# A change to a kernel

A Trainium2 kernel in Tile. Each change is traced through the code before it is run; then its result is given, and at the end why.

## The inputs

From the reference program:

~~~python
D_MODEL = 1024
BATCH = 1
SEQ = 256
DEPTH = 2
DEC_BATCH = 8
DEC_SEQ = 1
PAST_LEN = 256
PAGE_SIZE = 128
N_A_LAYERS = DEPTH // 2
N_B_LAYERS = DEPTH - N_A_LAYERS
S5_GROUP = 16
S5_GROUPS = D_MODEL // S5_GROUP
S5_STATE = 64
DT_MIN = 1e-3
DT_MAX = 1e-1
D_FF = 4 * D_MODEL
HEAD_DIM = 64
N_Q_HEADS = D_MODEL // HEAD_DIM
N_KV_HEADS = 4
Q_PER_KV = N_Q_HEADS // N_KV_HEADS
N_BRANCH = 3
CMP_BLOCK = 32
SEL_BLOCK = 64
N_SEL = 16
WINDOW = 512
CMP_HIDDEN = 4 * HEAD_DIM
Q_BLOCK = 64
ROPE_THETA = 10000.0
RMS_EPS = 1e-6
FORCE_SCORE = 1e3
kernel_name = 's5_nsa_yoco_decoder_step'
~~~

The reference program's inputs, by name, type and shape:

~~~text
x_prompt: float32 [1, 256, 1024]
x_sample: float32 [8, 1, 1024]
cache_cmp_kv: float32 [20, 128, 2, 4, 64]
cache_slc_kv: float32 [20, 128, 2, 4, 64]
cache_win_kv: float32 [8, 256, 2, 4, 64]
state_s5: float32 [1, 8, 64, 64, 2]
page_table: int32 [8, 2]
norm_mix: float32 [2, 1024]
norm_mlp: float32 [2, 1024]
w_up: float32 [2, 1024, 4096]
w_down: float32 [2, 4096, 1024]
s5_a_re: float32 [1, 64, 64]
s5_a_im: float32 [1, 64, 64]
s5_log_dt: float32 [1, 64]
s5_b_re: float32 [1, 64, 64, 16]
s5_b_im: float32 [1, 64, 64, 16]
s5_c_re: float32 [1, 64, 16, 64]
s5_c_im: float32 [1, 64, 16, 64]
s5_d: float32 [1, 1024]
s5_w_glu: float32 [1, 1024, 2048]
kv_norm: float32 [1024]
w_kv: float32 [1024, 1536]
k_norm: float32 [3, 64]
cmp_pos: float32 [2, 32, 64]
cmp_w1: float32 [2, 2048, 256]
cmp_w2: float32 [2, 256, 64]
nsa_w_in: float32 [1, 1024, 1072]
q_norm: float32 [1, 64]
nsa_w_o: float32 [1, 1024, 1024]
~~~

## The kernel

This version passes the check below. Parts that the changes do not touch are left out, as marked.

~~~python
import math
from contextlib import ExitStack
import numpy as np
import concourse.bass as bass
import concourse.tile as tile
from concourse import mybir
from concourse.masks import make_identity
NEG = -1e30
def _rope_tab(pos):
    f = np.power(np.float32(10000.0), -np.arange(32, dtype=np.float32) / np.float32(32)).astype(np.float32)
    a = np.asarray(pos, np.float32)[:, None] * f[None]
    c, s = np.cos(a), np.sin(a)
    return np.concatenate([c, c], 1), np.concatenate([-s, s], 1)
def shape_constants():
# ... lines 15 to 57 left out
    return np.ascontiguousarray(np.concatenate(list(d.values()), 1).astype(np.float32)), off
# ... lines 59 to 73 left out
NT = 264
# ... lines 75 to 79 left out
def exp_acc(nc, pool, out, x, shape):
    V = nc.vector
    t, k, r, q = (pool.tile(shape, F32, tag=f"ex{i}", name=f"ex{i}") for i in range(4))
    s2 = pool.tile(shape, I32, tag="ex4", name="ex4")
# ... lines 84 to 86 left out
    V.tensor_scalar(s2, t.bitcast(I32), 23, None, ALU.logical_shift_left)
# ... lines 88 to 92 left out
    V.scalar_tensor_tensor(out, q, 1.0, s2.bitcast(F32), ALU.add, ALU.mult)
def rsqrt_steps(nc, pool, out, v, shape, bufs=None):
    V = nc.vector
# ... lines 96 to 118 left out
F = dict(a=2, c=8, g=1, d=5, e=4)
def s5_stage(K, filler):
    nc, A, O = K.nc, K.A, K.O
    ident, ps = K.ident, K.ps
    V, S, G = nc.vector, nc.scalar, nc.gpsimd
# ... lines 124 to 126 left out
        return K.e8.tile(shape, dt, tag="e8", name=name)
# ... lines 128 to 233 left out
    pm = ps("tr")
# ... lines 235 to 237 left out
            for b in range(2):
                nc.tensor.matmul(pm[:, 0:73], sameT, sq[:, h, q, b], start=(h + q + b == 0), stop=(h + q + b == 9))
    E, ET, e3 = [None, None], [None, None], [None, None]
    for h in range(2):
        TT(Bl[:, h], Bl[:, h], gB[:, h].unsqueeze(1).to_broadcast([128, 2, 16, 16]), ALU.mult)
    def big(shape):
        n = int(np.prod(shape[1:]))
        return tp.tile([128, 2048], F32, tag="big", name="big")[:, 0:n]
    def powers_in(h):
        E[h] = e8([128, 2, 16, 4, 16], f"E{h}")
        e3[h] = p.tile([128, 2, 16, 16], F32, tag="e3", name="e3")
        cb = lambda x: x.unsqueeze(3).to_broadcast([128, 2, 16, 16])
        TT(e3[h], Bl[:, h], cb(ZR[:, h]), ALU.mult)
        w = big([128, 2, 16, 16]).rearrange("p (r s c) -> p r s c", r=2, c=16)
        TT(w, Bl[:, h, ::-1], cb(ZQ[:, h]), ALU.mult)
        TT(e3[h], e3[h], w, ALU.add)
        S.activation(E[h][:, :, :, 3], e3[h], AF.Copy)
        kb = lambda x: x[:, 1:4, h].unsqueeze(4).to_broadcast([128, 3, 2, 16, 16])
        o = E[h][:, :, :, 2::-1].rearrange("p r s t c -> p t r s c")
        TT(o, e3[h].unsqueeze(1).to_broadcast([128, 3, 2, 16, 16]), kb(PR), ALU.mult)
        w = big([128, 3, 2, 16, 16]).rearrange("p (k r s c) -> p k r s c", k=3, r=2, c=16)
        TT(w, e3[h][:, ::-1].unsqueeze(1).to_broadcast([128, 3, 2, 16, 16]), kb(CQ), ALU.mult)
        TT(o, o, w, ALU.add)
    def bbar_block(h):
        for b in range(2):
            hs = slice(64 * b, 64 * b + 64)
            S.activation(Bb[hs, :, :, 16 * b:16 * b + 16], e3[h][hs], AF.Copy)
    def transpose_in(h):
        ET[h] = e8([128, 8, 2, 128], f"ET{h}")
        ETf = ET[h].rearrange("p q r x -> p (q r) x")
        for i in range(0, 16, 4):
            pt = ps("tr")
            for j in range(4):
                q, ri = (i + j) // 2, (i + j) % 2
                nc.tensor.transpose(pt[:, 128 * j:128 * j + 128],
                                    E[h][:, ri, 2 * q:2 * q + 2].rearrange("p a t c -> p (a t c)"), ident)
            S.activation(ETf[:, i:i + 4], pt[:, 0:512].rearrange("p (n x) -> p n x", x=128), AF.Copy)
    St = [None, None]
    bu = p.tile([128, 2, 2, 16, 8], F32, tag="m2b", name="bu")
    def chunk_in(h):
        St[h] = e8([128, 2, 16, 73], f"St{h}")
        for ri in range(2):
# ... lines 280 to 286 stand in the diff
                    o = 146 * q + 73 * ri
                    for b in range(2):
                        for a in range(2):
                            nc.tensor.matmul(pt[a][64 * b:64 * b + 64, o:o + 73],
                                             ET[h][64 * a:64 * a + 64, qq, ri, 64 * b:64 * b + 64],
                                             U[64 * a:64 * a + 64, h, qq, b], start=True, stop=True)
            for a in range(2):
                pv_ = pt[a][:, 0:146 * n].rearrange("p (q r n) -> p r q n", r=2, n=73)
                sl = slice(2 * q0 + a, 2 * (q0 + n), 2)
                S.activation(St[h][:, :, sl, 8:73], pv_[:, :, :, 8:73], AF.Copy)
                S.activation(bu[:, h, :, sl], pv_[:, :, :, 0:8], AF.Copy)
    Fc = [None, None]
    def powers_out(h):
        Fc[h] = e8([128, 4, 2, 16, 16], f"Fc{h}")
        sh = [128, 4, 2, 16, 16]
        kb = lambda x: x[:, 1:5, h].unsqueeze(4).to_broadcast(sh)
        TT(Fc[h], Cl[:, h].unsqueeze(1).to_broadcast(sh), kb(PR), ALU.mult)
        w = big(sh).rearrange("p (k r s c) -> p k r s c", k=4, r=2, c=16)
        TT(w, Cl[:, h, ::-1].unsqueeze(1).to_broadcast(sh), kb(PQ), ALU.mult)
        TT(Fc[h], Fc[h], w, ALU.add)
    def expand(h):
        for b in range(2):
            hs = slice(64 * b, 64 * b + 64)
            S.activation(Fb[hs, :, :, :, 16 * b:16 * b + 16].rearrange("p k r s c -> p (k r s) c"),
                         Fc[h][hs].rearrange("p k r s c -> p (k r s) c"), AF.Copy)
    Kb = [None, None]
    dgn = sm.tile([128, 8], F32, name="dgn")
    dsk = sm.tile([128, 8, 16], F32, name="dsk")
    def kernels(h):
        Kb[h] = e8([128, 4, 4, 128], f"Kb{h}")
        zero(Kb[h].rearrange("p f d x -> p (f d x)"), 2048)
        pt = ps("mm")
        for f4 in range(4):
            o = 64 * f4
            for qd in range(4):
                sl = 4 * f4 + qd
                rows = slice(32 * qd, 32 * qd + 32)
                for ri in range(2):
                    nc.tensor.matmul(pt[rows, o + 16:o + 64], Bb[:, ri, sl], Fc[h][:, 0:3, ri, sl],
                                     start=(ri == 0), stop=(ri == 1))
                for ri in range(2):
                    nc.tensor.matmul(pt[rows, o:o + 16], Bb[:, ri, sl], Cl[:, h, ri, sl], start=(ri == 0), stop=False)
# ... lines 329 to 376 left out
    def conv(ft, py):
        for d in range(4):
            nc.tensor.matmul(py[:, 8 + 64 * d if d else 0:NT], Kb[ft // 4][:, ft % 4, d],
                             xh[:, ft, 8 if d else 0:NT - 64 * d], start=(d == 0), stop=False)
    def from_states(ft, py, eng):
        for t in range(4):
            for ri in range(2):
                for qd in range(4):
                    sl = 4 * (ft % 4) + qd
                    c0 = 8 if t else 0
                    nc.tensor.matmul(py[32 * qd:32 * qd + 32, c0 + 64 * t:72 + 64 * t], Fb[:, t, ri, sl],
                                     St[ft // 4][:, ri, sl, c0:72], start=False, stop=(t == 3 and ri == 1))
        ge = tp.tile([128, NT], F32, tag="ge", name="ge", bufs=2)
        S.activation(ge, py[:, 0:NT], AF.Gelu_apprx_tanh)
        S.activation(yh[0][:, ft], ge, AF.Copy)
        eng.tensor_tensor(yl[0][:, ft], ge, yh[0][:, ft].bitcast(F32), ALU.subtract)
# ... lines 393 to 408 left out
    chunk_in(1)
    pr = ps("tr")
    for t in range(4):
        lhs = etau[:, t:t + 1].to_broadcast([128, 128])
        for o, c, n in ((0, 16, 56), (56, 9, 7), (63, 72, 1)):
            nc.tensor.matmul(pr[:, 8 + 64 * t + o:8 + 64 * t + o + n], lhs, rB[:, c:c + n], start=True, stop=True)
        if t == 3:
            nc.tensor.matmul(pr[:, 0:8], lhs, rB[:, 0:8], start=True, stop=True)
    rb = sm.tile([128, NT], F32, name="rb")
    S.activation(rb, pr[:, 0:NT], AF.Copy)
    powers_out(0)
    TT(dgn, K.vec[:, 0:8], K.vec[:, 40:48], ALU.mult)
    TT(dsk, selq.unsqueeze(1).to_broadcast([128, 8, 16]), dgn.unsqueeze(2).to_broadcast([128, 8, 16]), ALU.mult)
    expand(0)
    scan_tables()
    kernels(0)
    bbar_block(1)
    xh = e8([128, 8, NT], "xhat")
    def xhat(h):
        f = slice(4 * h, 4 * h + 4)
        TT(xh[:, f], xp[:, f], rb.unsqueeze(1).to_broadcast([128, 4, NT]), ALU.mult)
    up(0)
    xhat(0)
    carry(0)
    filler(F["c"])
    yh[0], yl[0] = e8([128, 8, NT], "gh", F32R), e8([128, 8, NT], "gl", F32R)
    down(0, 0, 16)
    powers_out(1)
    filler(F["g"])
    pys = {}
    for ft in range(3):
        pys[ft] = ps("mm")
        conv(ft, pys[ft])
    for ft in range(4):
        if ft == 3:
            pys[ft] = ps("mm")
            conv(ft, pys[ft])
        from_states(ft, pys[ft], G)
    xhat(1)
    expand(1)
    kernels(1)
    up(1)
# ... lines 451 to 457 stand in the diff
        down(1, 8 * i, 8)
        for ft in (4 + 2 * i, 5 + 2 * i):
            from_states(ft, pys[ft], V)
    sn = p.tile([128, 2, 2, 16, 8], F32, tag="e3", name="sn")
    fin = sm.tile([128, 2, 2, 16], F32, name="fin")
    fw = sm.tile([128, 2, 16], F32, name="fw")
    for h in range(2):
        b_ = tp.tile([128, 2, 16, 8], F32, tag="sb", name="sb", bufs=1)
        m = lambda t: t[:, 1, h].unsqueeze(3).to_broadcast([128, 2, 16, 8])
        G.tensor_tensor(sn[:, h], st[:, h], m(PR), ALU.mult)
        G.tensor_tensor(b_, st[:, h, ::-1], m(PQ), ALU.mult)
        G.tensor_tensor(sn[:, h], sn[:, h], b_, ALU.add)
        G.tensor_tensor(sn[:, h, 0], sn[:, h, 0], bu[:, h, 0], ALU.add)
        G.tensor_tensor(sn[:, h, 1], sn[:, h, 1], bu[:, h, 1], ALU.subtract)
        c = St[h][:, :, :, 71]
        G.tensor_tensor(fin[:, h], c, SR[:, 1, h], ALU.mult)
        G.tensor_tensor(fw, c[:, ::-1], SQ[:, 1, h], ALU.mult)
        G.tensor_tensor(fin[:, h], fin[:, h], fw, ALU.add)
        G.tensor_tensor(fin[:, h], fin[:, h], St[h][:, :, :, 72], ALU.add)
        G.tensor_scalar(fin[:, h, 1], fin[:, h, 1], -1.0, None, ALU.mult)
    nc.sync.dma_start(O["s5_sample"], sn)
    nc.sync.dma_start(O["s5_prompt"], fin)
    filler(1000)
    return yh[0], yl[0]
def wload(K, src):
    raw = K.wr.tile([128, 8, 128], F32, tag="raw", name="raw")
    K.nc.sync.dma_start(raw, src)
    return raw
def wsplit(K, raw, n=8, parts=None):
    nc = K.nc
    for c in range(0, n, 4):
        h = K.wh.tile([128, 4, 128], F32R, tag="wh", name="wh")
        l = K.wh.tile([128, 4, 128], F32R, tag="wl", name="wl")
        for cols, src in parts or [(slice(0, 128), raw)]:
            nc.scalar.activation(h[:, :, cols], src[:, c:c + 4], AF.Copy)
            nc.vector.tensor_tensor(l[:, :, cols], src[:, c:c + 4], h[:, :, cols].bitcast(F32), ALU.subtract)
        for k in range(4):
            yield c + k, h[:, k], l[:, k]
def mm3(nc, out, wh, wl, xh, xl, start, stop):
    nc.tensor.matmul(out, wh, xh, start=start, stop=False)
    nc.tensor.matmul(out, wh, xl, start=False, stop=False)
    nc.tensor.matmul(out, wl, xh, start=False, stop=stop)
def split_x(K, src, h, l, g=None):
# ... lines 501 to 507 left out
class Norm:
    def __init__(self, K):
        self.K = K
# ... lines 511 to 513 left out
        nc, K = self.K.nc, self.K
# ... lines 515 to 521 left out
    def meansq(self):
        nc, K = self.K.nc, self.K
        pt = K.ps("tr")
# ... lines 525 to 528 left out
def glu(K, gh, gl, xp, x, on_tile):
    nc = K.nc
    wv = K.A["s5_w_glu"]
    for m in range(8):
        pts = []
        for i in (1, 0):
            raw = wload(K, wv[i, m])
            pt = K.ps("mm")
            pts.append(pt)
# ... lines 538 to 543 left out
        nc.vector.tensor_tensor(z, pts[1][:, 0:NT], sg, ALU.mult)
# ... lines 545 to 549 left out
def mlp(K, layer, xh, xl, norm, x, on_tile, side):
# ... lines 551 to 554 left out
    for m in range(32):
        raw = wload(K, wu[m])
        pt = K.ps("mm")
# ... lines 558 to 568 left out
    for m in range(8):
        pt = K.ps("mm")
# ... lines 571 to 583 left out
PO = 'po'
NEG = -1e30
NPOOL = 20
def e8(K, shape, name, dt=F32):
    return K.e8.tile(shape, dt, tag="e8", name=name)
# ... lines 589 to 591 left out
    K.w2 = c.tile([128, 4, 64], F32, name="w2")
    nc.scalar.dma_start(K.w2, K.A["cmp_w2"].rearrange("(x p) e -> p x e", p=128))
    K.gk = c.tile([128, 4, 64], F32, name="gk")
    nc.scalar.dma_start(K.gk.rearrange("p a d -> p (a d)"), K.A["gains"].broadcast_to((128, 256)))
def comp_setup(K):
# ... lines 597 to 599 left out
    K.ccT = c.tile([128, 2, 64], F32, name="ccT")
    rope_tables(K, K.ccT[:, 0], K.ccT[:, 1], K.cst("ccC"), K.cst("ccS"), 0)
    K.bias = c.tile([128, 4], F32, name="cbias")
    K.vcs = c.tile([128, 2, 64], F32, name="vcs")
    K.kcT = c.tile([128, 2, 64], F32, name="kcT")
# ... lines 605 to 609 left out
    G.tensor_tensor(T2[:, 32:64], s[:, 32:64], g[:, 0:32], ALU.mult)
def comp_norm(K, pool, out, src, n):
    nc, V = K.nc, K.nc.vector
    sq = pool.tile([n, 64], F32, tag="cn", name="csq", bufs=3)
    ss = pool.tile([n, 1], F32, tag="cs1", name="css", bufs=2)
    nc.scalar.activation(sq, src, AF.Square, accum_out=ss)
    V.tensor_scalar(ss, ss, 1.0 / 64, EPS, ALU.mult, ALU.add)
    ri = pool.tile([n, 1], F32, tag="cs1", name="cri", bufs=2)
    rsqrt_bits(nc, pool, ri, ss, [n, 1])
    y = pool.tile([n, 64], F32, tag="cn", name="cy", bufs=3)
    t = pool.tile([n, 64], F32, tag="cn", name="ct", bufs=3)
    V.tensor_tensor(y, src, K.ccT[0:n, 0], ALU.mult)
    V.tensor_tensor(t.rearrange("p (a b) -> p a b", a=2), src.rearrange("p (a b) -> p a b", a=2)[:, ::-1],
                    K.ccT[0:n, 1].rearrange("p (a b) -> p a b", a=2), ALU.mult)
    V.tensor_tensor(y, y, t, ALU.add)
    V.tensor_scalar(out, y, ri[:, 0:1], None, ALU.mult)
def sample_compress(K):
    nc = K.nc
    S, V, G = nc.scalar, nc.vector, nc.gpsimd
    pt = K.cp.tile([1, 16], I32, name="ptab")
    nc.sync.dma_start(pt, K.A["page_table"])
    K.pages = [nc.sync.value_load(pt[0:1, i:i + 1], min_val=0, max_val=NPOOL - 1) for i in range(16)]
    w1v = K.A["cmp_w1"]
    def load(s, hf):
        blk = K.fil.tile([128, 17, 8, 16], F32, tag="blk", name="blk", bufs=2)
        f = lambda t: t.rearrange("p l x -> p (l x)")
        for pg in range(16):
            nc.sync.dma_start(f(blk[:, pg]), K.A["cache_cmp"][s, hf, bass.ds(K.pages[pg], 1)].rearrange("o p x -> (o p) x"))
        nc.sync.dma_start(f(blk[:, 16]), K.A["cmp_pos"][s, hf])
        return blk
    def load_w(s, lc):
        w = K.wr.tile([128, 4, 256], F32, tag="raw", name="w1")
        nc.sync.dma_start(w, w1v[s][:, 4 * lc:4 * lc + 4])
        return w
    order = [(s, hf) for s in range(2) for hf in range(2)]
    blk = {o: load(*o) for o in order[:2]}
    comp_loads(K)
    yield
    comp_setup(K)
    yield
    w = {}
    for s in range(2):
# ... lines 652 to 658 stand in the diff
                    ll = 4 * lc + l
                    nc.tensor.matmul(pts[hf][:, 0:272], w[s, lc][:, l, 128 * hf:128 * hf + 128], blk[s, lc // 2][:, :, ll % 8],
                                     start=(ll == 0), stop=(ll == 15))
                if l == 1:
                    yield
            if s == 0 and lc % 2:
                blk[1, lc // 2] = load(1, lc // 2)
            yield
        if s == 0:
            K.chid = e8(K, [128, 2, 2, 256], "chid")
        for hf in range(2):
            bi = K.bias[:, 2 * s + hf:2 * s + hf + 1]
            S.activation(bi, pts[hf][:, 256:257], AF.Copy)
            S.activation(K.chid[:, s, hf], pts[hf][:, 0:256], AF.Gelu_apprx_tanh, bias=bi)
def comp_tail(K):
    nc = K.nc
    for bh in range(2):
        pc = K.ps("fl")
        for s in range(2):
            for hf in range(2):
                nc.tensor.matmul(pc[:, 64 * s:64 * s + 64], K.chid[:, s, hf, 128 * bh:128 * bh + 128],
                                 K.w2[:, 2 * s + hf], start=(hf == 0), stop=(hf == 1))
        nc.vector.tensor_copy(K.vcs[:, bh], pc[:, 64:128])
        kc = K.ld.tile([128, 64], F32, tag="cn", name="kc", bufs=3)
        comp_norm(K, K.ld, kc, pc[:, 0:64], 128)
        pk = K.ps("fl")
        nc.tensor.transpose(pk[0:64, 0:128], kc, K.ident)
        for g in range(4):
            nc.scalar.activation(K.kcT[64 * (g % 2):64 * (g % 2) + 64, g // 2, 32 * bh:32 * bh + 32],
                         pk[0:64, 0:128].rearrange("d (x g) -> d g x", g=4)[:, g], AF.Copy)
        yield
def sample_keys(K):
    nc = K.nc
    S, V, G = nc.scalar, nc.vector, nc.gpsimd
    yield from comp_tail(K)
    K.KTs = [e8(K, [128, 2, 2, 522], f"KTs{i}") for i in range(4)]
    for b in range(8):
        kt = K.KTs[b // 2][:, b % 2]
        G.tensor_copy(kt[:, :, 0:8], K.kcT[:, :, 8 * b:8 * b + 8])
        for pg in range(2):
            nc.sync.dma_start(kt[:, :, 8 + 128 * pg:136 + 128 * pg], K.A["slc_kT"][bass.ds(K.pages[2 * b + pg], 1)]
                              .rearrange("o p g t -> (o p) g t"))
# ... lines 701 to 704 left out
    K.gvec = K.tb.tile([128, 4], F32, name="gvec")
    nc.scalar.dma_start(K.gvec, K.A["gain_cols"])
    nc.vector.tensor_scalar(K.gvec[:, 3:4], K.gvec[:, 3:4], 0.125, None, ALU.mult)
    K.triR = K.tb.tile([128, 128], F32R, name="triR")
    nc.vector.tensor_copy(K.triR, K.cst("tri"))
    K.identR = K.tb.tile([128, 128], F32R, name="identR")
    nc.vector.tensor_copy(K.identR, K.ident)
    K.T = {}
# ... lines 713 to 717 left out
        K.T[nm] = (t1, t2)
def kv_setup(K):
    at = K.at
    K.sK = at.tile([128, 12, 8], F32, name="sK")
    K.KTp = at.tile([128, 2, 2, 256], F32, name="KTp")
    K.Vp = at.tile([128, 2, 2, 256], F32, name="Vp")
    K.vnew = at.tile([8, 2, 256], F32, name="vnew")
    K.Qbd = at.tile([128, 8, 2, 32], F32, name="Qbd")
    K.nc.gpsimd.memset(K.Qbd, 0.0)
    K.kv, K.done = {}, {}
def token_scales(K, norm):
    nc, V = K.nc, K.nc.vector
    at, ak = K.at, K.ak
    vx = norm.meansq()
    pt = K.ps("tr")
# ... lines 733 to 739 left out
    K.rt = at.tile([128, 3], F32, name="rt")
    rsqrt_bits(nc, ak, K.rt, vt, [128, 3])
    K.et = at.tile([128, 2], F32, name="et")
    V.tensor_scalar(K.et, vt[:, 0:2], EPS, None, ALU.mult)
    K.es = at.tile([128, 8], F32, name="es")
    V.tensor_scalar(K.es, vx[:, 0:8], EPS, None, ALU.mult)
    pr = K.ps("tr")
# ... lines 747 to 750 left out
    K.rstd = at.tile([128, NT], F32, name="rstd")
    nc.scalar.activation(K.rstd, pr[:, 0:NT], AF.Copy)
def kv_dense(K, br, xh, xl, queue, side):
# ... lines 754 to 756 left out
    for j in range(4):
        raw = wload(K, wv[4 * br + j])
        pt = K.ps("mm")
# ... lines 760 to 762 left out
        K.done[br] = j + 1
        if br > 0 and j == 1:
            queue.append(kv_post(K, br))
# ... lines 766 to 770 left out
    pt = K.ps(tag)
# ... lines 772 to 777 left out
    pt = K.ps(tag)
# ... lines 779 to 783 left out
def kv_post(K, br):
    nc = K.nc
    S, V, G = nc.scalar, nc.vector, nc.gpsimd
# ... lines 787 to 792 left out
    pk = token_major(K, "tr", kv[:, 0:2])
# ... lines 794 to 796 left out
    feature_major(K, "tr", K.KTp[:, :, br - 1], tm[:, :, 0:256])
    while K.done[br] < 4:
        yield
    pv = token_major(K, "tr", kv[:, 2:4])
# ... lines 801 to 805 left out
    ps8 = K.ps("tr")
# ... lines 807 to 812 left out
    S, V, G = nc.scalar, nc.vector, nc.gpsimd
# ... lines 814 to 842 left out
    K.w1p = [e8(K, [128, 2, 4, 256], f"w1p{i}") for i in range(2)]
    for lc in range(4):
        K.nc.sync.dma_start(K.w1p[lc // 2][:, lc % 2], w1v[0][:, 4 * lc:4 * lc + 4])
def prompt_compress(K):
    nc = K.nc
    S, V, G = nc.scalar, nc.vector, nc.gpsimd
# ... lines 849 to 851 left out
    K.blkP = ak.tile([128, 2, 16, 32], F32, tag="QT", name="blkP", bufs=1)
# ... lines 853 to 856 left out
        pt = K.ps(PO)
# ... lines 858 to 876 left out
    pc = K.ps(PO)
    for s in range(2):
        for hf in range(2):
            nc.tensor.matmul(pc[0:32, 64 * s:64 * s + 64], hid[:, s, hf], K.w2[:, 2 * s + hf],
                             start=(hf == 0), stop=(hf == 1))
    vc = ak.tile([32, 64], F32, name="vcp")
    V.tensor_copy(vc, pc[0:32, 64:128])
    kc = ak.tile([32, 64], F32, tag="cn", name="kcp", bufs=3)
    comp_norm(K, ak, kc, pc[0:32, 0:64], 32)
    yield
    K.kcb = at.tile([128, 2, 16], F32, name="kcb")
# ... lines 888 to 897 left out
    K.vcm = at.tile([64, 2, 8, 64], F32, name="vcm")
# ... lines 899 to 902 left out
def gates(K, xh, xl):
    nc = K.nc
    S, V, G = nc.scalar, nc.vector, nc.gpsimd
# ... lines 906 to 908 left out
    pt = K.ps("mm")
# ... lines 910 to 915 left out
    K.gp = at.tile([128, 2, 16, 3], F32, name="gp")
    pg = K.ps("tr")
# ... lines 918 to 920 left out
    K.gs = at.tile([128, 2, 3], F32, name="gs")
    pg = K.ps("tr")
    for bh in range(2):
        lt = ak.tile([48, 4, 32], F32, tag="pct", name="glt", bufs=1)
        V.tensor_tensor(lt, g[:, 4 * bh:4 * bh + 4].unsqueeze(2).to_broadcast([48, 4, 32]),
                        K.cst("maskH")[0:48].unsqueeze(1).to_broadcast([48, 4, 32]), ALU.mult)
        nc.tensor.matmul(pg[:, 4 * bh:4 * bh + 3], lt.rearrange("p b h -> p (b h)"), K.cst("sel3")[0:48],
                         start=True, stop=True)
    S.activation(K.gs, pg[:, 0:8].rearrange("p (b x) -> p b x", b=2)[:, :, 0:3], AF.Copy)
def q_dense(K, xh, xl, gp, queue):
    nc = K.nc
    S, V, G = nc.scalar, nc.vector, nc.gpsimd
    wv = K.A["w_q"][gp]
    for rp in range(2):
        for r in range(2):
            raw = wload(K, wv[2 * rp + r])
            pt = K.ps("mm")
# ... lines 938 to 940 left out
            if r == 1:
                G.tensor_copy(K.sK[:, 4 + 4 * gp + 2 * rp:6 + 4 * gp + 2 * rp], K.qr[gp][:, 2 * rp:2 * rp + 2, 0:8])
                queue.append(q_post(K, gp, rp))
            yield
def q_post(K, gp, rp):
    tag = "mm" if gp else "tr"
# ... lines 947 to 952 left out
def prompt_attn(K, oh, ol, side):
    nc = K.nc
    S, V, G = nc.scalar, nc.vector, nc.gpsimd
    aa = K.aa
    pcts = {}
    def cmp_branch(gp):
        cS = aa.tile([128, 2, 8, 8], F32, tag="cS", name="cS", bufs=1)
        pcs = K.ps('po' if gp else PO)
        for qt in range(2):
            for r in range(4):
                o = 64 * qt + 16 * r
                nc.tensor.matmul(pcs[:, o:o + 16], K.QT[:, 4 * gp + r, 128 * qt:128 * qt + 128], K.kcb[:, gp],
                                 start=True, stop=True)
        V.tensor_tensor(cS, pcs[:, 0:128].rearrange("p (q h n) -> p q h n", q=2, h=8),
                        K.cst("cmask").rearrange("p (q n) -> p q n", q=2).unsqueeze(2).to_broadcast([128, 2, 8, 8]),
                        ALU.add)
        m = aa.tile([128, 2, 8], F32, tag="cm", name="cm", bufs=2)
        V.tensor_reduce(m, cS, AX.X, ALU.max)
        V.scalar_tensor_tensor(m, m, -1e29, m, ALU.is_gt, ALU.mult)
        V.tensor_tensor(cS, cS, m.unsqueeze(3).to_broadcast([128, 2, 8, 8]), ALU.subtract)
        S.activation(cS, cS, AF.Exp)
        dn = aa.tile([128, 2, 8], F32, tag="cd", name="cd", bufs=2)
        V.tensor_reduce(dn, cS, AX.X, ALU.add)
        V.tensor_scalar(dn, dn, 1e-30, None, ALU.max)
        V.reciprocal(dn, dn)
        gv = K.gp[:, :, 8 * gp:8 * gp + 8, 0].rearrange("p q (g r) -> p q r g", g=2)
        for qt in range(2):
            V.tensor_tensor(dn[:, qt].rearrange("p (r g) -> p r g", g=2), dn[:, qt].rearrange("p (r g) -> p r g", g=2),
                            gv[:, qt], ALU.mult)
        V.tensor_tensor(cS, cS, dn.unsqueeze(3).to_broadcast([128, 2, 8, 8]), ALU.mult)
        pt = K.ps('po' if gp else PO)
        for qt in range(2):
            nc.tensor.transpose(pt[0:64, 128 * qt:128 * qt + 128], cS[:, qt].rearrange("p h n -> p (h n)"), K.ident)
        pcts[gp] = aa.tile([64, 256], F32, tag="pct", name="pct", bufs=2)
        S.activation(pcts[gp], pt[0:64, 0:256], AF.Copy)
    def scores(gp, rp, u):
        pair = K.ps("s2")
        banks = [pair[:, 0:512], pair[:, 512:1024]]
# ... lines 991 to 1007 left out
    def softmax(gp, rp, u, banks):
# ... lines 1009 to 1011 left out
        for g2 in range(2):
# ... lines 1013 to 1017 left out
            V.tensor_reduce(nm, sv, AX.X, ALU.max, negate=True)
            for i in range(n):
                S.activation(P[:, i], sv[:, i], AF.Exp, bias=nm[:, i:i + 1], accum_out=den[:, i:i + 1])
            V.reciprocal(den, den)
            g = K.gp[:, 0, head:head + 2, 1:3] if u == 0 else K.gp[:, 1, head:head + 1, 1:3]
            dv = den.rearrange("p (h b) -> p h b", b=2)
            V.tensor_tensor(dv, dv, g, ALU.mult)
            if (u > 0, g2) in PDA:
                for i in range(n):
                    S.activation(P[:, i], P[:, i], AF.Copy, scale=den[:, i:i + 1])
            else:
                (G if (u > 0, g2) in PDP else V).tensor_tensor(P, P, den.unsqueeze(2).to_broadcast([128, n, L]), ALU.mult)
            out.append(P)
        return out
    def transposed(gp, rp, u, Ps, PTs):
        for g2 in range(2):
            pt = K.ps("tr")
            Pf = Ps[g2].rearrange("p n k -> p (n k)")
            for j in range(4):
                nc.tensor.transpose(pt[:, 128 * j:128 * j + 128], Pf[:, 128 * j:128 * j + 128], K.ident)
            if u == 0:
                for r2 in range(2):
                    S.activation(PTs[r2][:, g2, :, 0:128],
                                 pt[:, 256 * r2:256 * r2 + 256].rearrange("p (b k) -> p b k", b=2), AF.Copy)
            else:
                dst, src = PTs[u - 1][:, g2, :, 128:384], pt.rearrange("p (b k) -> p b k", b=2)
                if g2 in CPA:
                    S.activation(dst, src, AF.Copy)
                else:
                    V.tensor_copy(dst, src)
    def values(gp, r, PT):
        po = K.ps(PO)
        nc.tensor.matmul(po[:, 0:256], K.vcm[:, gp, 2 * r:2 * r + 2].rearrange("p a d -> p (a d)"), pcts[gp],
                         start=True, stop=False)
        for br in range(2):
            for kt in range(2):
                for g2 in range(2):
                    g = 2 * gp + g2
                    rhs = PT[:, g2, br, 0:256] if kt == 0 else PT[:, g2, br, 256:384]
                    nc.tensor.matmul(po[64 * g2:64 * g2 + 64, 128 * kt:256], K.Vp[:, kt, br, 64 * g:64 * g + 64], rhs,
                                     start=False, stop=(br == 1 and kt == 1))
        split_x(K, po[:, 0:256], oh[:, 4 * gp + r, 8:NT], ol[:, 4 * gp + r, 8:NT])
# ... lines 1060 to 1069 stand in the diff
            gp, rp, u = units[i - 2]
            if u == 0:
                PTs = [aa.tile([128, 2, 2, 384], F32, tag="PT", name="PT", bufs=3) for _ in range(2)]
            transposed(gp, rp, u, sm.pop(i - 2), PTs)
            if u > 0:
                values(gp, 2 * rp + u - 1, PTs[u - 1])
        side(i, cmp_branch)
def rsqrt_pool(nc, pool, out, v, shape):
    G = nc.gpsimd
    y = pool.tile(shape, F32, tag="rs0", name="rs0")
    a = pool.tile(shape, F32, tag="rs1", name="rs1")
    s = pool.tile(shape, I32, tag="rs2", name="rs2")
    nc.vector.tensor_scalar(s, v.bitcast(I32), 1, None, ALU.logical_shift_right)
    nc.vector.tensor_scalar(y.bitcast(I32), s, -1.0, float(0x5F3759DF), ALU.mult, ALU.add)
    for i in range(3):
        G.tensor_tensor(a, y, y, ALU.mult)
        G.tensor_tensor(a, a, v, ALU.mult)
        G.tensor_scalar(a, a, -0.5, 1.5, ALU.mult, ALU.add)
        G.tensor_tensor(out if i == 2 else y, a, y, ALU.mult)
def sample_qk(K):
    nc = K.nc
    S, V, G = nc.scalar, nc.vector, nc.gpsimd
    at, ak = K.at, K.aa
    f = lambda t: t.rearrange("p a b -> p (a b)")
    sq = ak.tile([128, 12, 8], F32, name="ssq")
    S.activation(f(sq), f(K.sK), AF.Square)
    pt = K.ps("mm")
    nc.tensor.matmul(pt[:, 0:96], K.cst("bone"), f(sq), start=True, stop=True)
    v = ak.tile([128, 4, 8, 4], F32, tag="pe", name="sv", bufs=1).rearrange("p a b c -> p (a b c)")[:, 0:96]
    V.tensor_tensor(v.rearrange("p (a b) -> p a b", b=8), pt[:, 0:96].rearrange("p (a b) -> p a b", b=8),
                    K.es.unsqueeze(1).to_broadcast([128, 12, 8]), ALU.add)
    ri = ak.tile([128, 96], F32, name="sri")
    if 1:
        rsqrt_pool(nc, ak, ri, v, [128, 96])
    else:
        rsqrt_bits(nc, ak, ri, v, [128, 96])
    V.tensor_tensor(f(sq), f(K.sK), ri, ALU.mult)
    for (a, b, gi) in ((0, 2, 1), (2, 4, 2), (4, 12, 3)):
        V.tensor_scalar(sq[:, a:b], sq[:, a:b], K.gvec[:, gi:gi + 1], None, ALU.mult)
    pt = K.ps("mm")
    nc.tensor.matmul(pt[:, 0:96], K.cst("rot"), f(sq), start=True, stop=True)
    sR = at.tile([128, 12, 8], F32, name="sR")
    cs = K.cst("cs256")
    V.tensor_scalar(f(sq), f(sq), cs[:, 0:1], None, ALU.mult)
    V.scalar_tensor_tensor(f(sR), pt[:, 0:96], cs[:, 1:2], f(sq), ALU.mult, ALU.add)
    for i in range(4):
        for br in range(2):
            G.tensor_copy(K.KTs[i][:, :, :, 264 + 257 * br].rearrange("p b g -> p g b"),
                          sR[:, 2 * br:2 * br + 2, 2 * i:2 * i + 2])
    nc.sync.dma_start(K.O["new_k"], sR[:, 0:4])
    nc.sync.dma_start(K.O["new_v"], K.vnew)
    for gp in range(2):
        for g2 in range(2):
            hs = slice(64 * g2, 64 * g2 + 64)
            c = 8 * gp + 4 * g2
            G.tensor_copy(K.Qbd[hs, :, gp, c:c + 4].rearrange("p b r -> p r b"), sR[hs, 4 + 4 * gp:8 + 4 * gp])
def load_values(K, bh):
    nc = K.nc
    t = [e8(K, [128, 4, 2, 256], f"vr{bh}{br}") for br in range(2)]
    for b4 in range(4):
        b = 4 * bh + b4
        for pg in range(2):
            nc.sync.dma_start(t[0][:, b4, pg], K.A["slc_v"][bass.ds(K.pages[2 * b + pg], 1)]
                              .rearrange("o t x -> (o t) x"))
        nc.sync.dma_start(t[1][:, b4], K.A["cache_win_kv"][b, :, 256:512].rearrange("(g t) x -> t g x", t=128))
    return t
def sample_attn(K, oh, ol):
    nc = K.nc
    S, V, G = nc.scalar, nc.vector, nc.gpsimd
    aa = K.aa
# ... lines 1140 to 1146 stand in the diff
                    b = 4 * bh + b4
                    nc.tensor.matmul(pp[32 * b4:32 * b4 + 32, 0:n], K.Qbd[:, b, gp],
                                     K.KTs[b // 2][:, b % 2, gp, o:o + n], start=(gp == 0), stop=(gp == 1))
        if bh == 0:
            vr[1] = load_values(K, 1)
        yield
        P = aa.tile([128, 522], F32, tag="sP", name="sP", bufs=1)
        m = aa.tile([128, 3], F32, tag="sm", name="sm", bufs=2)
        den = aa.tile([128, 3], F32, tag="sden", name="sden", bufs=2)
        segs = ((p1[:, 0:8], 0, 8), (p1[:, 8:265], 8, 265), (p2[:, 0:257], 265, 522))
        for i, (src, a, b) in enumerate(segs):
            V.tensor_reduce(m[:, i:i + 1], src, AX.X, ALU.max, negate=True)
        for i, (src, a, b) in enumerate(segs):
            S.activation(P[:, a:b], src, AF.Exp, bias=m[:, i:i + 1], accum_out=den[:, i:i + 1])
        V.reciprocal(den, den)
        V.tensor_tensor(den, den, K.gs[:, bh], ALU.mult)
        for i, (src, a, b) in enumerate(segs):
            V.tensor_scalar(P[:, a:b], P[:, a:b], den[:, i:i + 1], None, ALU.mult)
        yield
        pe = aa.tile([128, 4, 8, 4], F32, tag="pe", name="pe", bufs=1)
        for b in range(4):
            V.tensor_tensor(pe[:, b], K.cst("pexp").rearrange("p (b n g) -> p b n g", b=4, g=4)[:, b],
                            P[:, 0:8].unsqueeze(2).to_broadcast([128, 8, 4]), ALU.mult)
        pn = aa.tile([128, 2, 8], F32, tag="pn", name="pn", bufs=1)
        for br in range(2):
            c = 264 + 257 * br
            V.tensor_scalar(pn[:, br], K.cst("mask8")[:, 8 * bh:8 * bh + 8], P[:, c:c + 1], None, ALU.mult)
        pt = K.ps("mm")
        for j, c in enumerate((8, 136, 265, 393)):
            nc.tensor.transpose(pt[:, 128 * j:128 * j + 128], P[:, c:c + 128], K.ident)
        pts = [K.tmp.tile([128, NT], F32, tag="t", name="pts") for _ in range(2)]
        for br in range(2):
            S.activation(pts[br][:, 0:256], pt[:, 256 * br:256 * br + 256], AF.Copy)
        yield
        pt = K.ps("mm")
        nc.tensor.transpose(pt[:, 0:128], pe.rearrange("p b n g -> p (b n g)"), K.ident)
        for br in range(2):
            nc.tensor.transpose(pt[0:8, 128 + 128 * br:256 + 128 * br], pn[:, br], K.ident)
        ptx = aa.tile([128, 3, 128], F32, tag="ptx", name="ptx", bufs=1)
        S.activation(ptx[:, 0], pt[:, 0:128], AF.Copy)
        S.activation(ptx[0:8, 1:3], pt[0:8, 128:384].rearrange("p (a x) -> p a x", a=2), AF.Copy)
        yield
        po = K.ps("mm")
        for br in range(2):
            nc.tensor.matmul(po[:, 0:256], ptx[0:8, 1 + br], K.vnew[:, br], start=(br == 0), stop=False)
        for br in range(2):
            for pg in range(2):
# ... lines 1194 to 1207 stand in the diff
        src = pt[0:64, 0:128].rearrange("d (b h) -> d h b", b=4)
        for gp in range(2):
            for g2 in range(2):
                c = 8 * gp + 4 * g2
                S.activation(os[64 * g2:64 * g2 + 64, 4 * gp:4 * gp + 4, 4 * bh:4 * bh + 4], src[:, c:c + 4], AF.Copy)
        yield
    split_x(K, os, oh[:, :, 0:8], ol[:, :, 0:8])
def out_proj(K, oh, ol, x, split, on_tile):
    nc = K.nc
    wv = K.A["nsa_w_o"]
    def part(m, gps):
        n = 4 * len(gps)
        raw = K.wr.tile([128, n, 128], F32, tag="raw", name="raw")
        nc.sync.dma_start(raw, wv[m][:, 4 * gps[0]:4 * gps[0] + n])
        pt = K.ps("mm")
        for k, h, l in wsplit(K, raw, n):
            kk = 4 * gps[0] + k
            mm3(nc, pt[:, 0:NT], h, l, oh[:, kk], ol[:, kk], k == 0, k == n - 1)
        nc.vector.tensor_tensor(x[:, m], x[:, m], pt[:, 0:NT], ALU.add)
        if gps[-1] == 1:
            on_tile(m)
    for m in range(split):
        part(m, (0,))
    for m in range(8):
        part(m, (1,) if m < split else (0, 1))
def build(ctx, tc, A, O):
    nc = tc.nc
    K = Ctx()
    K.nc, K.tc, K.A, K.O = nc, tc, A, O
    _, off = shape_constants()
    cp = K.cp = ctx.enter_context(tc.tile_pool(name="cp", bufs=1))
    phase = ExitStack()
    pools = {}
    def psum(ctx, name, bufs):
# ... lines 1242 to 1248 stand in the diff
    psum(ctx, "pc", PSC)
    psum(phase, "pp", PSA)
    wid = max(v[1] for v in off.values())
    ctile = cp.tile([128, wid], F32, name="cst")
    K.cst = lambda n: ctile[:, off[n][0]:off[n][1]]
    K.ident, K.mask4 = cp.tile([128, 128], F32, name="ident"), K.cst("mask4")
    make_identity(nc, K.ident)
    K.ones = cp.tile([128, 128], F32, name="ones")
    nc.vector.memset(K.ones, 1.0)
    K.vec = cp.tile([128, 198], F32, name="vec")
    K.e8 = ctx.enter_context(tc.tile_pool(name="e8", bufs=E8N))
    K.wr = ctx.enter_context(tc.tile_pool(name="wr", bufs=4))
    K.load_cst = lambda: nc.scalar.dma_start(ctile, A["cst"])
    ft = lambda dt, name: e8(K, [128, 8, NT], name, dt)
    K.wh = ctx.enter_context(tc.tile_pool(name="wh", bufs=4))
    with ExitStack() as es:
        K.fil = es.enter_context(tc.tile_pool(name="fil", bufs=1))
        K.s5p = es.enter_context(tc.tile_pool(name="s5", bufs=1))
        K.s5s = es.enter_context(tc.tile_pool(name="s5s", bufs=1))
        K.s5t = es.enter_context(tc.tile_pool(name="s5t", bufs=1))
        es.enter_context(tc.manual_schedule())
        steps = sample_compress(K)
        def filler(n):
            for _ in range(n):
                next(steps, None)
        gh, gl = s5_stage(K, filler)
    K.act = ctx.enter_context(tc.tile_pool(name="act", bufs=1))
    K.tmp = ctx.enter_context(tc.tile_pool(name="tmp", bufs=6))
    K.tb = ctx.enter_context(tc.tile_pool(name="tb", bufs=1))
    x = ft(F32, "x")
    xh, xl = ft(F32R, "xh"), ft(F32R, "xl")
    n1 = Norm(K)
    def on1(m):
        split_x(K, x[:, m], xh[:, m], xl[:, m], K.vec[:, 16 + m:17 + m])
        n1.add(x[:, m])
    glu(K, gh, gl, K.xp, x, on1)
    with ExitStack() as es:
        K.hid = es.enter_context(tc.tile_pool(name="hid", bufs=1))
        kh, kl = ft(F32R, "kh"), ft(F32R, "kl")
        n2 = Norm(K)
        def on2(m):
            split_x(K, x[:, m], kh[:, m], kl[:, m], K.vec[:, 32 + m:33 + m])
            n2.add(x[:, m])
            if m == 1:
                compress_weights(K)
        K.ld = es.enter_context(tc.tile_pool(name="ld", bufs=2))
        keys = sample_keys(K)
        def side(m):
            next(keys, None)
            if m == 10:
                attn_tables(K)
            if m >= 16 and m % 2:
                b = (m - 16) // 2
                with tc.issue_after([i for i in nc.cur_bb.bb.instructions if i.engine == nc.sync.engine][-1]):
                    nc.sync.dma_start(O["win_old"][b], A["cache_win_kv"][b, 1:256])
# ... lines 1304 to 1310 stand in the diff
        K.QT = K.at.tile([128, 8, 256], F32, name="QT")
        with ExitStack() as ek:
            K.ak = ek.enter_context(tc.tile_pool(name="ak", bufs=1))
            kv_setup(K)
            queue, comp, qs = [], [], []
            def steps_of(plan):
                it = iter(plan)
                def step():
                    while queue and next(queue[0], "end") == "end":
                        queue.pop(0)
                    for c in next(it, ""):
                        next((comp if c == "c" else qs)[0], None)
                return step
            def split_q():
                K.qh, K.ql = ft(F32R, "qh"), ft(F32R, "ql")
                for m in range(8):
                    split_x(K, x[:, m], K.qh[:, m], K.ql[:, m], K.vec[:, 8 + m:9 + m])
                    yield
            qs.append(split_q())
            def step_0():
                if not K.kv.get("scales"):
                    K.kv["scales"] = True
                    token_scales(K, n2)
            kv_dense(K, 0, kh, kl, queue, step_0)
            kv_scale(K)
            queue.append(kv_post(K, 0))
            comp.append(prompt_compress(K))
            step = steps_of(PLAN)
            kv_dense(K, 1, kh, kl, queue, step)
            K.qr = {0: K.ak.tile([128, 4, NT], F32, tag="kv", name="qr0", bufs=3)}
            def do_kv2():
                kv_dense(K, 2, kh, kl, queue, step)
            def do_q0():
                for _ in q_dense(K, K.qh, K.ql, 0, queue):
                    step()
            for f in (do_kv2, do_q0) if KVQ else (do_q0, do_kv2):
                f()
            gates(K, K.qh, K.ql)
            step()
            K.qr[1] = ft(F32, "qr1")[:, 0:4]
            queue1 = []
            q1 = q_dense(K, K.qh, K.ql, 1, queue1)
            for i in range(Q1):
                next(q1)
                step()
            while queue:
                step()
            for _ in comp[0]:
                pass
        oh, ol = ft(F32R, "oh"), ft(F32R, "ol")
        with ExitStack() as ek:
            K.aa = ek.enter_context(tc.tile_pool(name="aa", bufs=1))
            def side_a(cmp_branch):
                yield from q1
                for q in queue1:
                    yield from q
                cmp_branch(1)
                yield
            def side_b():
                sample_qk(K)
                yield
                yield from sample_attn(K, oh, ol)
            steps = []
            def side(i, cmp_branch):
                if not steps:
                    steps.extend([side_a(cmp_branch), side_b()])
                for _ in range(SIDE[i]):
# ... lines 1378 to 1387 stand in the diff
            split_x(K, x[:, m], yh[:, m], yl[:, m], K.vec[:, 24 + m:25 + m])
            n3.add(x[:, m])
        out_proj(K, oh, ol, x, SPLIT, on3)
    with ExitStack() as es:
        K.hid = es.enter_context(tc.tile_pool(name="hid", bufs=1))
        def on4(m):
# ... lines 1394 to 1405 stand in the diff
_OUTS = (("y", (8, 128, 264)), ("cmp_kv", (128, 4, 264)), ("slc_kv_prompt", (256, 512)), ("win_kv_prompt", (256, 512)),
         ("win_old", (8, 255, 512)), ("new_k", (128, 4, 8)), ("new_v", (8, 2, 256)),
         ("s5_prompt", (128, 2, 2, 16)), ("s5_sample", (128, 2, 2, 16, 8)))
def tiles(w, k=8):
    K_, M = w.shape
    return w.reshape(K_ // (128 * k), k, 128, M // 128, 128).transpose(3, 0, 2, 1, 4)
def inputs_of(x):
    cat = np.concatenate
    cmp = x["cache_cmp_kv"].reshape(20, 4, 2, 8, 2, 2, 4, 64).transpose(5, 2, 0, 4, 7, 3, 1, 6).reshape(2, 2, 20, 128, 128)
    pos = x["cmp_pos"].reshape(2, 2, 8, 128).transpose(0, 1, 3, 2)
    slc, win = x["cache_slc_kv"], x["cache_win_kv"]
    w_in = x["nsa_w_in"][0]
    wq = w_in[:, 0:1024].reshape(8, 128, 2, 2, 4, 64).transpose(2, 4, 1, 0, 3, 5).reshape(2, 4, 128, 8, 128)
    wo = x["nsa_w_o"][0].reshape(2, 2, 4, 64, 8, 128).transpose(4, 1, 3, 0, 2, 5).reshape(8, 128, 8, 128)
    gains = cat([x["k_norm"].reshape(1, 192), x["q_norm"].reshape(1, 64)], 1)
    vecs = cat([x["norm_mix"].reshape(16, 128), x["norm_mlp"].reshape(16, 128), x["kv_norm"].reshape(8, 128),
                x["s5_d"].reshape(8, 128)])
    xs, xpr = x["x_sample"].reshape(8, 1024), x["x_prompt"].reshape(256, 1024)
    uc = xpr.reshape(8, 8, 4, 2, 8, 2, 2, 16).transpose(5, 2, 7, 3, 4, 6, 1, 0).reshape(2, 4, 16, 2, 8, 2, 64)
    us = xs.reshape(8, 2, 8, 2, 2, 16).transpose(3, 5, 1, 2, 4, 0)[:, None]
    us = cat([np.zeros((2, 3, 16, 2, 8, 2, 8), us.dtype), us], 1)
    chunks = cat([us, np.zeros((2, 4, 16, 2, 8, 2, 1), us.dtype), uc[..., 56:63], uc[..., 0:56], uc[..., 63:64]], -1)
    chunks = chunks.reshape(128, 2, 8, 2, 73)
    cols = xpr.reshape(8, 8, 4, 8, 128).transpose(4, 3, 2, 1, 0).reshape(128, 8, 256)
    cols = cat([xs.reshape(8, 8, 128).transpose(2, 1, 0), cols], 2)
    al = [x[n].reshape(32, 2, 64).transpose(1, 2, 0).reshape(128, 32) for n in ("s5_a_re", "s5_a_im")]
    al = np.stack(al + [np.repeat(x["s5_log_dt"].reshape(32, 2).T, 64, 0)], 1)
    return dict(
        x_chunks=chunks, x_cols=cols, s5_al=al, vecs=cat([vecs.T, small_constants()], 1),
        s5_b=np.stack([x[n].reshape(2, 16, 2, 64, 16).transpose(2, 3, 0, 1, 4).reshape(128, 2, 16, 16)
                       for n in ("s5_b_re", "s5_b_im")], 2),
        s5_c=np.stack([x[n].reshape(2, 16, 2, 16, 64).transpose(2, 4, 0, 1, 3).reshape(128, 2, 16, 16)
                       for n in ("s5_c_re", "s5_c_im")], 2),
        s5_gain=np.repeat(x["norm_mix"][0].reshape(2, 16, 2, 16).transpose(2, 0, 1, 3), 64, 0),
        state_s5=x["state_s5"].reshape(8, 2, 16, 2, 64, 2).transpose(3, 4, 1, 5, 2, 0).reshape(128, 2, 2, 16, 8),
        gains=gains, gain_cols=cat([gains.reshape(4, 64), gains.reshape(4, 64)], 1).T,
        page_table=x["page_table"].reshape(1, 16), cache_cmp=cmp,
        slc_kT=slc[:, :, 0].reshape(20, 128, 2, 2, 64).transpose(0, 3, 4, 2, 1).reshape(20, 128, 2, 128),
        slc_v=slc[:, :, 1].reshape(20, 128, 256),
        win_kT=win[:, :, 0].reshape(8, 256, 2, 2, 64).transpose(0, 3, 4, 2, 1).reshape(8, 128, 2, 256),
        cache_win_kv=win.reshape(8, 256, 512),
        s5_w_glu=tiles(x["s5_w_glu"][0])[:, 0].reshape(2, 8, 128, 8, 128),
# ... lines 1448 to 1482 left out
~~~

## The check

Each version is built for the chip and then run in the instruction-level simulator with its race detector on. The run must end, and the outputs must be finite and agree with the reference within bounds. A version can fail by a data race, a semaphore race, a deadlock, NaN or inf, wrong values, a read of memory that it has not written, or a refusal by the build. The simulator fills memory that was never written with NaN and refuses most reads of bytes that still belong to an earlier tile. Tile gives a tile its slot at its first write; tiles of one tag take their slots in the order in which the code first writes them, while other ready work may be reordered; a deadlock over slots is found when the kernel is built.

## Change 1, to the kernel above

~~~diff
--- before.py
+++ after.py
@@ -280,7 +280,7 @@
             S.activation(St[h][:, ri, :, 0:8], st[:, h, ri], AF.Copy, scale=1.0 - 2 * ri)
         for q0 in range(0, 8, 3):
             n = min(3, 8 - q0)
-            pt = [ps("mm"), ps("tr")]
+            pt = [ps("mm"), ps("mm")]
             for q in range(n):
                 qq = q0 + q
                 for ri in range(2):
@@ -451,7 +451,7 @@
     filler(F["d"])
     carry(1)
     for ft in range(4, 8):
-        pys[ft] = ps("mm" if ft < 7 else "tr")
+        pys[ft] = ps("mm")
         conv(ft, pys[ft])
     filler(F["e"])
     for i in range(2):
@@ -652,7 +652,7 @@
         for lc in range(4):
             w[s, lc] = load_w(s, lc)
         yield
-        pts = [K.ps("fl"), K.ps("fl")]
+        pts = [K.ps("fl"), K.ps("fb")]
         for lc in range(4):
             for l in range(4):
                 for hf in range(2):
@@ -1060,10 +1060,11 @@
     units = [(gp, rp, u) for gp in range(2) for rp in range(2) for u in range(3)]
     sc, sm = {}, {}
     n = len(units)
-    cmp_branch(0)
     for i in range(n + 2):
         if i < n:
             sc[i] = scores(*units[i])
+        if i == 0:
+            cmp_branch(0)
         if 1 <= i <= n:
             sm[i - 1] = softmax(*units[i - 1], sc.pop(i - 1))
         if i >= 2:
@@ -1140,7 +1141,8 @@
     os = aa.tile([128, 8, 8], F32, name="os")
     vr = {0: load_values(K, 0)}
     for bh in range(2):
-        p1, p2 = K.ps("mm"), K.ps("mm")
+        pair = K.ps("s2")
+        p1, p2 = pair[:, 0:512], pair[:, 512:1024]
         for pp, o, n in ((p1, 0, 265), (p2, 265, 257)):
             for gp in range(2):
                 for b4 in range(4):
@@ -1194,14 +1196,14 @@
                 for b4 in range(4):
                     nc.tensor.matmul(po[32 * b4:32 * b4 + 32, 0:256], pts[br][:, 128 * pg + 32 * b4:128 * pg + 32 * b4 + 32],
                                      vr[bh][br][:, b4, pg], start=False, stop=(br == 1 and pg == 1))
-        pc = K.ps("mm")
-        nc.tensor.matmul(pc[:, 0:64], ptx[:, 0], K.vcs[:, bh], start=True, stop=True)
+        pc = po[:, 256:320]
+        nc.tensor.matmul(pc, ptx[:, 0], K.vcs[:, bh], start=True, stop=True)
         t = K.tmp.tile([128, NT], F32, tag="t", name="so")[:, 0:256].rearrange("p (g d) -> p g d", g=4)
         V.tensor_tensor(t, po[:, 0:256].rearrange("p (g d) -> p g d", g=4),
                         K.cst("maskg").unsqueeze(2).to_broadcast([128, 4, 64]), ALU.mult)
         o = aa.tile([128, 64], F32, tag="so2", name="so2", bufs=1)
         V.tensor_reduce(o, t.rearrange("p g d -> p d g"), AX.X, ALU.add)
-        V.tensor_tensor(o, o, pc[:, 0:64], ALU.add)
+        V.tensor_tensor(o, o, pc, ALU.add)
         yield
         pt = K.ps("mm")
         nc.tensor.transpose(pt[0:64, 0:128], o, K.ident)
@@ -1242,7 +1244,13 @@
         pool = ctx.enter_context(tc.tile_pool(name=name, bufs=1, space=PSUM))
         for tag in bufs:
             pools[tag] = pool, bufs[tag], tag
+    K.mm = ["mm"]
     def ps(tag):
+        if tag == "mm":
+            tag = K.mm[0]
+            K.mm.append(K.mm.pop(0))
+            if tag == "s2":
+                return ps(tag)[:, 0:512]
         pool, bufs, t = pools[tag]
         return pool.tile([128, 1024 if tag == "s2" else 512], F32, tag=t, name="ps_" + tag, bufs=bufs)
     K.ps = ps
@@ -1304,7 +1312,8 @@
         mlp(K, 0, xh, xl, n1, x, on2, side)
     phase.close()
     psum(ctx, "pa", PSB)
-    pools["mm"] = pools["fl"]
+    wide = ["fl", "s2", "s2"]
+    K.mm = list(wide)
     with ExitStack() as es:
         K.at = es.enter_context(tc.tile_pool(name="at", bufs=1))
         K.aq = es.enter_context(tc.tile_pool(name="aq", bufs=1))
@@ -1378,10 +1387,12 @@
                     next(steps[0], None)
                 for _ in range(SIDB[i]):
                     next(steps[1], None)
+            K.mm = ["fl"]
             prompt_attn(K, oh, ol, side)
             for s in steps:
                 for _ in s:
                     pass
+            K.mm = list(wide)
         yh, yl = ft(F32R, "yh"), ft(F32R, "yl")
         n3 = Norm(K)
         def on3(m):
@@ -1394,12 +1405,12 @@
             nc.sync.dma_start(O["y"][m], x[:, m])
         mlp(K, 1, yh, yl, n3, x, on4, lambda m: None)
 E8N = 9
-PSC = dict(fl=2, tr=3)
-PSA = dict(mm=3)
-PSB = dict(s2=1,po=1)
-SIDE = (3,1,1,1,0,0,1,1,1,1,0,0,0,0)
-SIDB = (1,2,2,2,2,2,2,2,0,0,0,0,0,0)
-Q1 = 2
+PSC = dict(fl=1, tr=2)
+PSA = dict(mm=4, fb=1)
+PSB = dict(s2=2, po=1)
+SIDE = (1,1,1,2,2,2,1,1,1,1,0,0,0,0)
+SIDB = (0,0,0,1,2,2,2,2,2,2,2,0,0,0)
+Q1 = 1
 KVQ = 0
 PLAN = ('cccc', 'qqq', 'qqq', 'qq', '', 'c', 'c', 'c', 'c', 'c', '', 'c', 'c', 'c', 'c', 'c')
 SPLIT = 3
~~~

### Trace

1. The hunks, in order.
- `chunk_in`: the second PSUM tile moves from tag `tr` to `mm`.
- `pys[7]` moves from `tr` to `mm`.
- `sample_compress`: the second of `pts` moves from `fl` to a new tag `fb`.
- `prompt_attn`: `cmp_branch(0)` moves behind `scores(0)`.
- `sample_attn`: `p1, p2` become the halves of one `s2` tile.
- `pc` becomes columns 256:320 of `po`.
- `ps` gains a rotation list `K.mm`; `"s2"` in it yields half a pair.
- After `phase.close()` the list is `["fl","s2","s2"]`; it is `["fl"]` during `prompt_attn`, then wide again.
- Constants: PSUM counts, `SIDE`, `SIDB`, `Q1`.

2. PSUM space. Before: fl 2 + tr 3 + mm 3 = 8 banks, later fl 2 + tr 3 + s2 2 + po 1 = 8. After: fl 1 + tr 2 + mm 4 + fb 1 = 8, then 3 + two `s2` of 1024 fp32 (2 banks each) + po 1 = 8. The Trainium skill gives 8 banks of 2 KiB per partition. Both phases fit exactly.

3. `mm` in the S5 part, where order is manual. `chunk_in` takes two of four slots per trip of `q0` (0, 3, 6), and the ACT copies release them. `pys[0..2]` plus `pys[3]` fill four, and `from_states` releases them before `kernels(1)` needs one. Then `pys[4..7]` hold all four. Could `down(1, ...)` need an `mm` slot meanwhile? Its body is left out, but in the passing version `pys[4..6]` held all three `mm` slots at the same point, so an `mm` tile there could not have been placed. Nor does `pys[7]` hold a `tr` slot any longer, so two `tr` slots remain there, as before.

4. `tr` with two slots. `transpose_in` uses one at a time; `pm` may stay live across it, which makes two. `token_scales` has `vx`, `pt`, `pr`: `K.es` is computed from `vx` before `pr`, so even a PSUM `vx` is done by then. Some S5 lines that use `tr` are left out, and a third tile live at once there cannot be excluded. The printed places close.

5. `fl` and `fb`. `pts` holds one of each until the Gelu copies, then s = 1 reuses them. `filler(1000)` ends the generator inside the phase, so no `fb` tile outlives `pp`. In `comp_tail`, `pc` is last read in `comp_norm`; `pk` needs `kc`, which comes after those reads. One slot suffices.

6. The rotation. First trip: tag `fl`, list becomes `s2, s2, fl`; second and third give `ps("s2")[:, 0:512]`; the fourth is `fl` again. The half is one bank, and the users slice `[:, 0:NT]` from it. Before the phase closes, the list holds only `"mm"`, so `pools["s2"]` is not looked up too early; afterwards `"mm"` is not looked up in `pools`.

7. Generators and the new counts. `q_dense` yields four times; `Q1 = 1` leaves three. Cumulative `SIDE` after i = 0..9: before 3,4,5,6,6,6,7,8,9,10; now 1,2,3,5,7,9,10,11,12,13. Is QT written in program order before unit 6 (gp 1) reads it? Discounting the one extra yield, there are 8 steps by i = 5 against 6 before, so `q_post` is further along. `values` of gp 1 first runs at i = 9 (unit 7) and reads `pcts[1]`: 12 − 1 = 11 steps after i = 8, against 9. Both arrive before they are read.

8. `sample_qk` reads all of `K.sK`. The last copy of `K.sK` precedes q1's fourth yield, reached at the third side_a step, i = 2. `SIDB` starts side_b at i = 3, and `steps[0]` runs first. Closed by the counts: the last copy is emitted at i = 2, before side_b first runs at i = 3.

9. `s2` during attention. At iteration i, `sc[i]` is live while `softmax(i-1)` reads the other; two slots hold both. `SIDB` cumulative: 1 at i = 3, 3 at 4, 5, 7, 9 at i = 7. The sample pair for bh 0 is written in step 2 and read in step 3, both in `side(4)`; bh 1 has steps 8 and 9, both in `side(7)`. Thus the pair takes the slot freed by `softmax(i-1)` and its readers are emitted before `scores(i+1)`. The slot for `scores(i+1)` waits on those reads or on `softmax(i)`, neither of which needs `sc[i+1]`. No cycle.

10. `e8` order changes: formerly the `vr` tiles were first written at i = 1, before `oh, ol` at i = 3; now `oh, ol` come first. Count of 9: x, four KTs, qr1, oh, ol = 8 once qh and ql are released (q1's matmuls are all emitted by i = 2, and it ends at the next side_a step, in `side(3)`; the `values` of i = 3 may wait, but those reads do not need `oh`). The first `vr` makes 9. The second takes qr1's slot; the `q_post` reads of qr1 need no `vr`. The bh 1 pair of values waits for KTs[0] and KTs[1], released by the bh 0 scores. Then x, two KTs, oh, ol, four vr = 9. It closes with nothing spare.

11. `fl` as the only `mm` slot during attention. q1's tiles, `q_post`'s token and feature tiles, `sample_qk`'s and `sample_attn`'s are taken in turn. The feature transpose takes a result computed from the token tile, so those reads come first. The `q_post` body is left out. In `sample_attn` each `pt` is copied out before the next tile, and `po` is read into `o` before `pt` transposes `o`. No printed place holds two.

12. `pc = po[:, 256:320]`, with start=True in the bank of the `po` group. The Trainium skill's PSUM page says `first_mm` clears the bits of the whole bank in the quadrants written, though not the data. Does this break the sum in columns 0:256? The last `po` matmul, br 1 pg 1 with `stop=...`, stands before it, so nothing adds to 0:256 afterwards and the data stay. `pc` is ready earlier than `vr`; could it be moved ahead? Tile keeps two TensorE instructions of one bank in queue order, and the PSUM page says matmuls start and complete in program order. The DVE reads of `po` and `pc` come after both. 320 columns fit in the bank.

13. `cmp_branch(0)` after `scores(0)`: `pcts[0]` is first read by `values` at i = 3. `po` stays a one-slot tag, and `pcs` is read into `cS` before `pt` is needed. Closed.

14. Remaining: the tail loop `for s in steps` runs while the list is still `["fl"]`; `wide` is restored before `out_proj`, whose `part` holds one tile. `mlp` 1 has three tiles through the rotation. SBUF pools do not grow.

15. Weighing: no fault was found. The riskiest new access is the `pc` matmul in `po`'s bank, closed by the finished group and queue order; next is the `e8` order, closed by the count in step 10. The residual risk is a deadlock over `tr` or `fl` in unprinted lines. The forecast is a pass.

Verdict before the run: it passes the check (chance of passing: 80 in 100).

### Result

The version passed the check. It also gave the right result on a Trainium2 chip.

## Why change 1 passed

A near version read memory that it had not written, or went out of bounds:

~~~text
RuntimeError: Attempt to read data for sbuf tensor sK_4949 (id: 735) accessed memory that's potentially conflicting with
  - hh1_2294 (line 553, 
~~~

From that version to this one:

~~~diff
--- before.py
+++ after.py
@@ -1409,6 +1409,6 @@
 PSA = dict(mm=4, fb=1)
 PSB = dict(s2=2, po=1)
-SIDE = (1,1,1,1,1,1,1,1,1,1,0,0,0,0)
-SIDB = (1,2,2,2,2,2,2,2,0,0,0,0,0,0)
+SIDE = (1,1,1,2,2,2,1,1,1,1,0,0,0,0)
+SIDB = (0,0,0,1,2,2,2,2,2,2,2,0,0,0)
 Q1 = 1
 KVQ = 0
~~~

The place most easily broken is `sample_qk`, whose `S.activation(f(sq), f(K.sK), AF.Square)` reads all twelve columns of `K.sK`. Columns 8:10 and 10:12 are written by `q_dense` for gp 1, at the second and fourth of its four yields. With `Q1 = 1`, side_a owes three steps.

In this version `SIDE` gives one step at each of i = 0, 1, 2, so the 10:12 copy is emitted at i = 2. `SIDB = (0,0,0,1,...)` first runs side_b at i = 3, after `next(steps[0], None)`. The read follows every write in program order, and Tile orders it behind them.

The near version has the same `Q1` but `SIDB = (1,2,...)`. At i = 0 side_a has emitted only the 8:10 copy, and side_b then runs `sample_qk`; the copy for 10:12 comes two trips later. Those bytes had no write of their own and still counted as the earlier tile `hh1`, which the message names beside `sK`. The message is cut and does not name the reading instruction; that it is the Square is likely.

The rule, from the check's text and the message: most reads of bytes that still belong to an earlier tile are refused. Tile orders a read only behind writes already emitted. The kernel before the change used `Q1 = 2` with three side_a steps at i = 0, which finished `q_dense` first.

The trace in hindsight. Step 8 decided it: it placed the last `K.sK` copy at i = 2 and the first side_b step at i = 3, exactly the lines that separate the near version. Recounted and right: banks 8 and 8, the `SIDE` and `SIDB` sums, the `e8` count of 9. Step 4 rested on left-out S5 lines for `tr`, step 11 on the unprinted `q_post` body, and step 3 inferred an unprinted body's `mm` use from the old slot count; the pass settles these doubts over slots, since a program was built. The chip run with a right result is a separate fact. The last step ranked the `pc` matmul and the `e8` order as riskiest rather than `K.sK`.

To carry over. When a change retimes interleaved generators, such as the step counts `Q1`, `SIDE` and `SIDB` here, count for each tile that one generator fills and another reads whole at which trip its last write is emitted, and check that the reader's first step comes after it.
